# A change to a kernel

A Trainium2 kernel in raw Bass. Each change is traced through the code before it is run; then its result is given, and at the end why.

## The inputs

From the reference program:

~~~python
D_MODEL = 1024
BATCH = 1
SEQ = 256
DEPTH = 2
CTX_LEN = 256
GRID_W = 64
N_EVEN = (DEPTH + 1) // 2
N_ODD = DEPTH // 2
N_MOD = 9
D_FF = 2816
EPS = 1e-6
DA_HEADS = 4
DA_HD = 64
DA_VD = 2 * DA_HD
ML_HEADS = 4
ML_QK = 64
ML_V = 128
ML_CONV = 3
GLA_HEADS = 4
GLA_K = 128
GLA_V = 256
GLA_RANK = 16
GLA_TAU = 16.0
CHUNK = 64
Q_BLOCK = 128
ROPE_BASE = 10000.0
ROPE_AXIS = DA_HD // 2
EVEN_SPLITS = (DA_HEADS * 2 * DA_HD, DA_HEADS * 2 * DA_HD, DA_HEADS * DA_VD,
               2 * ML_HEADS * ML_QK, ML_HEADS * ML_V, ML_HEADS * ML_V, 4 * ML_HEADS)
EVEN_IN = sum(EVEN_SPLITS)
ODD_SPLITS = (GLA_HEADS * GLA_K, GLA_HEADS * GLA_K, GLA_HEADS * GLA_V, GLA_HEADS * GLA_V, 2 * GLA_RANK)
ODD_IN = sum(ODD_SPLITS)
_first_inputs = first_inputs
_narrow_inputs = first_inputs
N_MIXERS = 3
ROPE_THETA = 10000.0
LN_EPS = 1e-5
RMS_EPS = 1e-6
D_FF_2 = 4 * D_MODEL
MLA_HEADS = 8
MLA_Q_RANK = 512
MLA_KV_RANK = 256
MLA_NOPE = 128
MLA_ROPE = 64
MLA_V = 128
NA_HEADS = 16
def setup_inputs(seed=0):
    out = dict(first_inputs(seed))
    for name, value in second_inputs(seed + 1).items():
        if name != "x":
            out[name + "_2"] = value
    return out
def setup_inputs(seed=0):
    import zlib
    import numpy as np
    out = dict(_drawn_inputs(seed))
    spreads = {}
    factors = {'mlstm_conv_b': 3.464,
     'mlstm_norm_g': 3.177,
     'mla_q_norm_2': 8.0,
     'mla_kv_norm_2': 8.0,
     'na_b_qkv_2': 8.0,
     'na_rpb_2': 8.0}
    for name, (base, spread) in spreads.items():
        noise = np.random.default_rng([zlib.crc32(name.encode()), seed]).standard_normal(out[name].shape)
        drawn = base * np.exp(spread * noise) if base else spread * noise
        out[name] = jnp.asarray(drawn.astype(out[name].dtype))
    for name, factor in factors.items():
        out[name] = (out[name] * factor).astype(out[name].dtype)
    return out
~~~

## The kernel

This version passes the check below. Parts that the changes do not touch are left out, as marked.

~~~python
import math
from contextlib import ExitStack
import numpy as np
import concourse.bass as bass
from concourse import mybir
from concourse.alu_op_type import AluOpType as ALU
F32 = mybir.dt.float32
F32R = mybir.dt.float32r
BF16 = mybir.dt.bfloat16
ACT = mybir.ActivationFunctionType
AX = mybir.AxisListType
P = 128
# ... lines 13 to 17 left out
TT = T // P
# ... lines 19 to 24 left out
SLAB = 1024
RAWS, HIGHS = 8, 6
ADA_SLOTS = 6
HD = 64
# ... lines 29 to 32 left out
CTX, LAT = slice(0, NC_TOK), slice(NC_TOK, T)
STREAMS = ((0, CTX), (1, LAT))
GLA_CHUNK = 64
def constant_table():
    parts, at, n = [], {}, 0
# ... lines 38 to 42 left out
        at[name] = (n, n + a.shape[1])
# ... lines 44 to 56 left out
    masks = []
# ... lines 58 to 76 left out
    at, n = {}, 0
    for name, w in SMALL:
        at[name] = (n, n + w)
# ... lines 80 to 97 left out
def slabs(w, k_tiles):
    K, N = w.shape
    cols = SLAB // k_tiles
# ... lines 101 to 110 left out
    n_up, out, at, done = len(up) // len(down), [], 0, 0
# ... lines 112 to 126 left out
SIZES = {"ffn00": (8, 7, 7), "ffn01": (8, 7, 7), "ffn10": (8, 7, 7), "ffn11": (8, 7, 7), "cmlp0": (8, 8, 8, 8), "mlp0": (8, 8, 8, 8), "mlp1": (32,)}
# ... lines 128 to 193 left out
CTX_PART, LAT_PART, BOTH = 0, 1, 2
COLS = (CTX, LAT, slice(0, T))
# ... lines 196 to 235 left out
EVEN_Q, EVEN_K, EVEN_GATES, EVEN_MQK, EVEN_OP, EVEN_V, EVEN_WT = 0, 4, 8, 9, 13, 17, (25, 29)
# ... lines 237 to 243 left out
N_CHUNKS = NX_TOK // GLA_CHUNK
# ... lines 245 to 309 left out
def even_keys(u):
    return NC_TOK if u < 8 else T
# ... lines 312 to 319 left out
def skewed(n, names, more=lambda u: ()):
    for turn in turns(n, names, more):
        yield from turn
def turns(n, names, more=lambda u: ()):
    rest = []
    for i in range(n + len(names) - 1):
        now, due = [], [r.pop(0) for r in rest if r]
        for k in range(len(names) - 1, -1, -1):
            if 0 <= i - k < n:
                if names[k]:
                    now.append((names[k], i - k) if isinstance(names[k], str) else (*names[k], i - k))
                if k == len(names) - 1:
                    now += due
                    rest.append(list(more(i - k)))
        yield now
    while any(rest):
        yield [r.pop(0) for r in rest if r]
# ... lines 337 to 369 left out
    bank, n = ring.next(), SIZES[f][c]
# ... lines 371 to 390 left out
        last = c == len(sizes) - 1
# ... lines 392 to 399 left out
def ada_pieces(f, body, lead=()):
    _, first, n, _ = FFN[f]
    over, at = len(body) - 6 - len(lead), 0
    for i, piece in enumerate(body):
        cut = next((j for j, step in enumerate(piece) if step[0] in ("hidden_low", "done")), len(piece))
        steps = list(piece[:cut])
# ... lines 406 to 414 left out
        yield steps + list(piece[cut:])
def out_piece(name, k, half, p, ring):
    bank = ring.next()
# ... lines 418 to 431 left out
    bank = ring.next()
# ... lines 433 to 451 left out
        bank = ring.next()
        banks = (None, bank) if t else (bank, None)
        for at in range(0, k_slabs, n):
            yield [(kind, name, g, half, i, first + i, banks) for kind in ("tm", "tm_copy") for i in range(at, at + n)] + [
                ("done", first + i) for i in range(at, at + n) if t]
def in_groups(steps, sizes):
    steps, out = list(steps), []
# ... lines 459 to 483 left out
def beside(units, pieces):
    late = []
    for turn, first in units:
        yield from turn
# ... lines 488 to 496 left out
def apart(units, name):
    for turn in units:
        yield [s for s in turn if s[0] != name], [s for s in turn if s[0] == name]
def even_steps():
    ring = Ring(0, 6)
    yield from fm_pieces("even_gates", ring)[1][0]
    mv = list(tm_pieces("even_mv", ring))
    yield from weave(mv, [[("conv", 0)], [("conv", 1)], [("conv", 2)], [("conv", 3)], [("forget", 0)], [("forget", 1)]])
# ... lines 505 to 509 left out
    pieces = [fm_piece("even_qk", j, p, ring) for j in range(3, 8) for p in (0, 1)] + list(tm_pieces("even_v", ring))
    pieces += [fm_piece("even_mo", j, p, ring) for j in range(4) for p in (0, 1)]
    more = lambda u: ((("weigh", "ml", u // 2),) if u % 2 else ())
    units = list(apart(turns(16, ("ml_weights", "ml_normalise", "ml_combine", "ml_turn"), more), "ml_weights"))
    extra = [[] for _ in units]
    for j, at in enumerate((1, 2, 3, 4, 6, 8, 10, 12)):
        extra[at] = [("rope", "even", j, 6)]
    for w in range(7):
        extra[13 + w] = extra[13 + w] + [("add_squares", "ml", w)] + [("sum_squares", "ml", w - 1)] * (w > 0)
# ... lines 519 to 525 stand in the diff
        extra[at] = extra[at] + [("add_squares", "da", w)]
        if w < 7:
            extra[at + 1] = extra[at + 1] + [("sum_squares", "da", w)]
    extra[0] = [("sum_squares", "ml", 6), ("add_squares", "ml", 7)]
    extra[1], extra[2] = [("sum_squares", "ml", 7), ("even_stat", "ml", BOTH)], [("even_rstd", "ml", BOTH)]
    extra[8] = extra[8] + [("even_put", "ml", BOTH, j) for j in (0, 1)]
# ... lines 532 to 536 left out
    units = [(turn + extra[i], first) for i, (turn, first) in enumerate(units)]
# ... lines 538 to 543 left out
    yield from beside(units[:9], pieces)
    assert not pieces
    yield "scales", "n02"
    yield from beside(units[9:], outs)
# ... lines 548 to 553 left out
def even_spread(kind, p, j, ring):
    bank = ring.next()
    heads = (2 * j, 2 * j + 1) if kind == "da" else (j,)
    return [("spread", kind, p, j, bank)] + [("even_norm", kind, p, hd, bank) for hd in heads]
def gla_steps(hd):
    out = hd > 0
    more = hd + 1 < 4
    tag = ("gla", hd - 1)
    yield [("gla_keys", hd)] + [("gla_out", hd - 1)] * out + [("gla_decay0", hd + 1, 1, 3)] * more
    yield [("gla_scores", hd)] + [("gla_square", hd - 1)] * out + [("gla_decay1", hd + 1)] * more
    yield [("gla_state", hd), ("gla_inner", hd)] + [("gla_sum", hd - 1)] * out + [("gla_decay2", hd + 1)] * more
    yield [("gla_chunk", hd, 0)] + [("mean", tag, LAT_PART)] * out + [("gla_decay3", hd + 1)] * more
    yield [("gla_chunk", hd, 1)] + [("gla_factors", hd + 1)] * more
    yield [("gla_chunk", hd, 2)] + [("swish", hd - 1), ("gla_norm", hd - 1)] * out
    yield [("gla_chunk", hd, 3)]
def odd_steps():
# ... lines 570 to 573 left out
    yield from weave(fm_pieces("odd_q", first)[1] + list(tm_pieces("odd_tm", first, 0)), groups)
    ring = Ring(4, 2)
    r = fm_pieces("odd_r", ring)[1]
    pieces = list(tm_pieces("odd_tm", ring, 1)) + r[:4] + [None, r[4], None, r[5], None, r[6], None, r[7], None, None]
# ... lines 578 to 580 left out
    units = [([s for s in step if s[0] not in late], [s for s in step if s[0] in late]) for step in steps]
    yield from beside(units[:21], pieces)
    yield from beside(units[21:], outs)
# ... lines 584 to 596 left out
        bank = ring.next()
# ... lines 598 to 600 left out
        bank = ring.next()
        yield [("uk", p, i, t, bank), ("uk_copy", p, i, t, bank), *([("done", SLAB0[of(p, f"mla_uk{i}")])] if t == 3 else [])]
def pair_turns(kind, n, per):
    for i in range(n + 3):
        turn = []
        if i > 2 and (i - 2) % per == 0:
            turn += [("weigh", kind, 2 * ((i - 2) // per) - 2), ("weigh", kind, 2 * ((i - 2) // per) - 1)]
        if 0 <= i - 2 < n:
            turn.append((f"{kind}_turn", i - 2))
        if 0 <= i - 1 < n:
            turn.append((f"{kind}_normalise", i - 1))
        if i > 2 and (i - 2) % per == 0:
            turn += [("weigh_put", kind, 2 * ((i - 2) // per) - 2), ("weigh_put", kind, 2 * ((i - 2) // per) - 1)]
        yield turn, [(f"{kind}_scores", i)] if i < n else []
# ... lines 615 to 622 left out
def mla_front(p, ring, fill):
    kv, q = of(p, "mla_kv"), of(p, "mla_q")
    square, add = (lambda tag, k: ("small_square", tag, k)), (lambda tag, k: ("small_sum", tag, k))
    groups = [[square(kv, 0), square(kv, 1)],
              [add(kv, 0), add(kv, 1), square(q, 0), square(q, 1)],
              [("mean", kv, p), add(q, 0), add(q, 1), square(q, 2), square(q, 3)],
              [add(q, 2), add(q, 3), ("mla_norm", kv, 0), ("mla_norm", kv, 1)] + [("rope", "mla_k", 0, 7)] * (p == LAT_PART),
              [("mean", q, p)], []]
    yield from filled(groups, fill)
    uk, v = list(uk_pieces(p, 0, ring)), list(tm_pieces(of(p, "mla_v0"), ring))
# ... lines 633 to 640 left out
    ropes = [[("rope", "mla_q", j, 6 + j % 2)] for j in range(4)] if p == LAT_PART else [[]] * 4
    yield from weave(ropes, q0)
def mla_own(p, ring):
    q2, q3, uk = uq_pieces(p, 2, ring), uq_pieces(p, 3, ring), uk_pieces(p, 1, ring)
    return [next(which) for which in (q2, uk, q2, uk, q3, q3, uk, uk)] + list(tm_pieces(of(p, "mla_v1"), ring))
def mla_units(p):
    return list(pair_turns(of(p, "mla"), 8, 2))
def na_steps(ring):
# ... lines 649 to 658 left out
    units = list(pair_turns("na", 16, 2))
    for t in range(1, 8):
        if t > 1:
            units[2 * t - 4][0].append(("na_rpb", t))
        units[2 * t - 1][0].append(("na_bias", t))
    yield from beside(units[:18], pieces)
    last, _ = units[18]
# ... lines 666 to 803 left out
def beside_mlp0():
# ... lines 805 to 807 left out
    pieces = body[:13] + list(ada_pieces("mlp0", body[13:]))
# ... lines 809 to 821 left out
def places():
    order_of = [step[1] for step in order() if step[0] == "done"]
    assert sorted(order_of) == list(range(N_SLABS))
    at = [0] * N_SLABS
    for i, s in enumerate(order_of):
        at[s] = i
# ... lines 828 to 847 left out
        self.sem, self.value, self.at = sem, 0, {}
SIGNALS = (
    "inputs", "ones", *(f"tokens{i}" for i in range(DT // 2)), *(f"raw{i}" for i in range(RAWS)), "cond", "cond_col", *(f"{n}{i}" for n in ("ada", "ada_first") for i in range(ADA_SLOTS)), "ml_masks",
    "gla_gate", "ctx2", "na_bv", *(f"rpb{i}" for i in range(4)), "stored",
    "gemm", "summed", "swapped", "gates_turned", "scored", "turned", "weighed", "squares_added", "g_spread",
# ... lines 853 to 857 left out
    "conv_act", "conv_dve", "conv_out", "out_gate", "maxed", "exped", "turn_copy", "recip", "first_scaled", "combined",
# ... lines 859 to 861 left out
    "uq_out", "uk_out", "weights", "na_bias", "na_biased",
# ... lines 863 to 870 left out
        self.m, self.do, self.passed = m, engine, {}
    def wait_ge(self, name, key):
        if self.m.counting:
            return
        signal = self.m.signals[name]
        value = signal.at[key]
        if self.passed.get(name, 0) < value:
            self.passed[name] = value
            self.do.wait_ge(signal.sem, value)
    def mark(self, name, *keys, step=1):
        signal = self.m.signals[name]
        signal.value += step
        if self.m.counting:
            for key in keys:
                signal.at[key] = signal.value
        return signal.sem, step
class Model:
    def __init__(self, nc, stack, w, out):
# ... lines 889 to 892 left out
        sb = self.sb
# ... lines 894 to 907 left out
        self.neg_lam = sb("neg_lam", (P, 4))
        self.cols = [sb(f"cols{i}", (P, 8)) for i in range(6)]
        with ExitStack() as own:
            self.low = [sb(f"split_low{i}", (P, SLAB), F32R, own=own) for i in range(RAWS)]
        self.raw = [sb(f"raw{i}", (P, SLAB)) for i in range(RAWS)]
        self.high = [sb(f"split_high{i}", (P, SLAB), F32R) for i in range(HIGHS)]
        self.temp = [sb(f"temp{i}", (P, T)) for i in range(6)]
        self.acc = self.temp[5]
        self.squares = [sb(f"square{i}", (P, T)) for i in range(2)]
        self.ada_col = sb("ada_col", (P, 12, 2))
        self.cond_col = sb("cond_col", (P, 2 * DT))
        self.bank = [stack.enter_context(nc.psum_tensor(f"bank{i}", [P, 512], F32)) for i in range(8)]
        self.ada, self.cond, self.hidden, self.hidden_low, self.big = {}, {}, {}, {}, {}
        for f in ("ffn00", "ffn01", "ffn10", "mlp1"):
            with ExitStack() as own:
                self.feed_forward_memory(f, own)
        with ExitStack() as own:
            self.big["even"] = self.sb("even_big", (P, 35, T), own=own)
            self.masks = self.sb("ml_masks", (P, 2 * 3 * P), own=own)
# ... lines 927 to 969 left out
    def sb(self, name, shape, dtype=F32, own=None):
        return (own or self.stack).enter_context(self.nc.sbuf_tensor(f"sb_{name}", list(shape), dtype))
    def C(self, name, rows=P):
        a, b = self.c_at[name]
        return self.const[0:rows, a:b]
# ... lines 975 to 980 left out
        at = self.tokens_by(stage, first)
# ... lines 982 to 999 left out
        at = self.na_wt[c] if kind == "na" else self.mla_own[p][:, MLA_WT[c]:MLA_WT[c] + TT, :]
        return at[:, 0:n, :]
    def weighed(self, hd):
        return self.bank[6][:, hd % 2 * NX_TOK:(hd % 2 + 1) * NX_TOK]
    def scales_of(self, tag):
        return self.scales_c if tag in OF_CTX else self.scales
    def gates_of(self, stage):
# ... lines 1007 to 1012 stand in the diff
    return name if name == "na_q" else name.split("_")[0].removeprefix("c")
def part_of_tag(tag):
    return CTX_PART if tag[0] == "c" else LAT_PART
def chunk_of(f, h):
    return max(c for c in range(len(SIZES[f])) if chunk_at(f, c) <= h)
# ... lines 1018 to 1035 left out
    n, last = H_LAST_FIRST.get(tag, (0, None))
# ... lines 1037 to 1044 left out
def sync_program(m, sp):
    do, w = sp.do, m.w
# ... lines 1047 to 1054 left out
    def fetch(s):
        if s >= RAWS:
            sp.wait_ge("gemm", s - RAWS)
        do.dma_start(m.raw[s % RAWS][:, :], w["weights"][s, :, :]).then_inc(*sp.mark(f"raw{s % RAWS}", s, step=16))
# ... lines 1059 to 1067 left out
    def ml_masks():
        sp.wait_ge(*REGION["even"])
        do.dma_start(m.masks[:, :], w["ml_masks"]).then_inc(*sp.mark("ml_masks", "all", step=16))
# ... lines 1071 to 1110 left out
    at = ADA_FIRST.index(n) if n in ADA_FIRST else n
    if at >= ADA_SLOTS:
        before = (ADA_FIRST[at - ADA_SLOTS] if at - ADA_SLOTS < len(ADA_FIRST) else at - ADA_SLOTS)
# ... lines 1114 to 1117 left out
def pool_program(m, pool):
    do = pool.do
# ... lines 1120 to 1122 left out
    def add_up(kind, tag, k, p, new, other):
# ... lines 1124 to 1126 left out
        if tag == "cln01":
            pool.wait_ge("turned", ("mla", 7, 1))
        if tag == "n02":
            pool.wait_ge("turned", ("da", 14))
# ... lines 1131 to 1145 left out
    def rope(which, j, bank):
        x, tmp = rope_tile(m, which, j), rope_temp(m, which, j)
        pool.wait_ge("swapped", (which, j))
        do.tensor_tensor(x, x, m.C("cos"), ALU.mult).then_inc(*pool.mark("rope_cos", (which, j)))
        pool.wait_ge("rope_sin", (which, j))
        pool.wait_ge("rope_cos", (which, j))
        do.tensor_tensor(x, x, tmp, ALU.add).then_inc(*pool.mark("roped", (which, j)))
# ... lines 1153 to 1162 stand in the diff
    def even_norm(kind, p, j, bank):
        if kind == "da":
            return
        y = m.big["even"][:, EVEN_ML_Y[j], :]
        pool.wait_ge("out_gate", j)
# ... lines 1168 to 1177 left out
                pool.wait_ge("factor_act", ("kd", hd, d, p))
                do.tensor_tensor(kd, kd, m.big["odd"][:, ODD_K + hd, COLS[p]], ALU.mult).then_inc(*pool.mark("factor_pool", (hd, d)))
    def plain(tag, k, p):
        if p not in PLAIN[tag][1]:
            return
# ... lines 1183 to 1189 stand in the diff
            work[name](*args)
def rope_temp(m, which, j):
    if which == "even":
        return m.squares[j % 2][:, COLS[j // 2 % 2]]
    return m.temp[j + 1 if which == "mla_q" else 0][:, 0:NX_TOK]
# ... lines 1195 to 1211 left out
def scalar_program(m, act):
    do, identity = act.do, ACT.Identity
# ... lines 1214 to 1246 left out
    def square_of(i, src, cols, key, busy):
        if squares_busy[i]:
            act.wait_ge(*squares_busy[i])
        do.activation(m.squares[i][:, cols], src, ACT.Square).then_inc(*act.mark("squared", key))
# ... lines 1251 to 1259 left out
    def scaled(tag, k, p):
# ... lines 1261 to 1263 left out
        do.activation(m.hh[:, k, COLS[p]], m.temp[k % 5][:, COLS[p]], identity,
                      bias=m.mods[:, first + shift * DT + k, p:p + 1]).then_inc(*act.mark("h_high", (tag, k, p)))
    def plain(tag, k, p):
# ... lines 1267 to 1271 left out
        do.activation(m.temp[k % 5][:, COLS[p]], m.x[:, k, COLS[p]], identity, scale=m.scales_of(tag)[:, k, p:p + 1],
# ... lines 1273 to 1276 left out
    def plain_put(tag, k, p):
        act.wait_ge("plain", (tag, k, p))
        put_high(tag, k, p, m.temp[k % 5][:, COLS[p]])
# ... lines 1280 to 1297 left out
        i, before = h % n_hidden(f), h - n_hidden(f)
# ... lines 1299 to 1303 left out
    def fm(name, j, p, bank):
# ... lines 1305 to 1307 left out
        more = {"bias": m.S("na_b", 8 + j, 1)} if stage == "na" else {}
        if name == "even_qk" and j < 4:
            more = {"scale": HD ** -0.5}
        src = m.bank[bank][:, :] if p == BOTH else m.bank[bank][:, 0:NC_TOK]
        act.wait_ge("gemm", ("fm", name, j, p))
        do.activation(m.fm_tile(stage, FM[name][0][j], p), src, identity, **more).then_inc(
# ... lines 1314 to 1322 left out
    def forget(n):
        rows = m.rows
        if n == 0:
            act.wait_ge("fm_act", "even_gates")
            do.activation(rows(1), m.big["even"][32:40, EVEN_GATES, :], identity).then_inc(*act.mark("gate_act", "apart"))
            act.wait_ge("gate_act", "apart")
# ... lines 1329 to 1339 left out
    def lam():
        act.wait_ge("lambda_dve", "sums")
        do.activation(m.cols[5][:, 2:4], m.cols[5][:, 0:2], ACT.Exp).then_inc(*act.mark("lambda_act", "exp"))
    def conv(j):
        x, y = m.big["even"][:, EVEN_MQK + j, :], m.big["even"][:, EVEN_WT[0] + j, :]
        wait_for_tile(act, "even_mqk", j)
        do.activation(y, x, identity, scale=m.S("conv_w", 4 + j, 1), bias=m.S("conv_b", j, 1)).then_inc(*act.mark("conv_act", j))
# ... lines 1347 to 1353 left out
    def da_scores(u):
        n, col = even_keys(u), m.cols[u % 6]
        for c in range(2):
            act.wait_ge("maxed", ("da", u, c))
            act.wait_ge("turned", ("da", u - 3) if u >= 3 else ("ml", (15, 13, 14)[u]))
            do.activation(m.temp[2 * (u % 3) + c][:, 0:n], m.bank[(2 * u + c) % 3][:, 0:n], ACT.Exp, bias=col[:, c:c + 1],
                          accum_out=col[:, 2 + c:3 + c]).then_inc(*act.mark("exped", ("da", u, c)))
    def turn_copy(kind, u, w_t, qt, nk, bank, busy):
        act.wait_ge("turned", (kind, u))
        if busy is not None:
            act.wait_ge("weighed", busy)
        do.activation(w_t[:, 0:nk, qt * P:(qt + 1) * P], bank[:, 0:nk * P].rearrange("p (k n) -> p k n", k=nk), identity).then_inc(
# ... lines 1366 to 1373 left out
        at = EVEN_WT[w % 2]
# ... lines 1375 to 1393 left out
    def ml_weights(u):
        (_, hd, qt), n = even_unit(u), even_keys(u)
        for d in range(2):
# ... lines 1397 to 1399 left out
            if n == T:
                do.activation(t[:, CTX], m.bank[d][:, CTX], ACT.Exp, bias=floor).then_inc(*act.mark("exped", ("ml", u, d)))
            do.activation(t[:, n - NX_TOK:n], t[:, n - NX_TOK:n], ACT.Exp, bias=floor).then_inc(*act.mark("exped", ("ml", u, d)))
# ... lines 1403 to 1436 left out
    def gla_factors(hd):
        inv_tau = 1.0 / 16.0
        for d in range(2):
# ... lines 1440 to 1447 left out
            for p, cols in enumerate((CTX, LAT)):
                do.activation(gla_kd(m, hd, d, p), exc[:, cols], ACT.Exp, scale=inv_tau).then_inc(*act.mark("factor_act", ("kd", hd, d, p)))
# ... lines 1450 to 1454 left out
            do.activation(m.cols[(2 * hd + d) % 6][:, 0:4], ends, ACT.Exp, scale=inv_tau).then_inc(*act.mark("factor_act", ("dec", hd, d)))
# ... lines 1456 to 1477 left out
        first, at = (MLA_QC, 0) if tag.endswith("mla_q") else (MLA_KC, 4)
# ... lines 1479 to 1484 left out
    def pair_scores(kind, u, n):
        col = m.cols[u % 6]
        for c in range(2):
            act.wait_ge("maxed", (kind, u, c))
            if u >= 3:
                act.wait_ge("turned", (kind, u - 3, c))
            do.activation(m.temp[2 * (u % 3) + c][:, 0:n], m.bank[(2 * u + c) % 3][:, 0:n], ACT.Exp, bias=col[:, c:c + 1],
                          accum_out=col[:, 2 + c:3 + c]).then_inc(*act.mark("exped", (kind, u, c)))
# ... lines 1493 to 1498 left out
    def pair_turn(kind, u, p, nk):
        pair, qi = divmod(u, 2)
        for c in range(2):
            act.wait_ge("turned", (kind, u, c))
            if pair:
                act.wait_ge("weighed", (kind, 2 * pair - 2 + c))
            do.activation(m.weights_t(kind, p, c, nk)[:, :, qi * P:(qi + 1) * P],
                          m.bank[(3, 7)[c]][:, 0:nk * P].rearrange("p (k n) -> p k n", k=nk), identity).then_inc(
# ... lines 1507 to 1547 left out
def vector_program(m, dve):
    do = dve.do
# ... lines 1550 to 1705 left out
    def mult(f, h, p, bank):
        temp = m.temp[h % 2][:, COLS[p]]
# ... lines 1708 to 1710 left out
        do.tensor_tensor(temp, temp, src, ALU.mult).then_inc(*dve.mark("hidden_raw", (f, h, p)))
    def relu(f, h, p, bank):
        temp = m.hidden_temp(f, h, p)
        src = m.bank[bank][:, :] if p == BOTH else m.bank[bank][:, 0:NC_TOK]
        dve.wait_ge("relu", (f, h, p))
        do.tensor_tensor(temp, temp, src, ALU.mult).then_inc(*dve.mark("relu_squared", (f, h, p)))
    def hidden_low(f, h, p):
        i, cols = h % n_hidden(f), m.hidden_cols(f, p)
        dve.wait_ge("hidden_high", (f, h, p))
        do.tensor_tensor(m.hidden_low[f][i][:, cols], m.hidden_temp(f, h, p), m.hidden[f][i][:, cols].bitcast(F32),
# ... lines 1721 to 1745 left out
    def tm(name, g, half, i, s, banks):
# ... lines 1747 to 1749 left out
        cols = slice(g * 512, (g + 1) * 512)
        for t in range(2):
# ... lines 1752 to 1754 left out
            dst = m.vals(stage, first)[tt][:, cols]
            if stage == "na":
                dve.wait_ge("gemm", ("tm", name, g, tt))
                dve.wait_ge("na_bv", "all")
                do.tensor_tensor(dst, bank[:, :], m.bv[:, cols], ALU.add).then_inc(*dve.mark("tm_dve", (name, g, tt)))
# ... lines 1760 to 1762 left out
    def forget(n):
        rows, tot = m.rows, m.neg_lam[0:8, 2:3]
        isb, isf, one = m.C("is_bwd", 8), m.C("is_fwd", 8), m.C("ones")[0:8, 0:1]
# ... lines 1766 to 1805 left out
    def lam():
        l, col, tmp = (lambda j: m.S("lambda", j * HD, HD)), m.cols[5], m.fcol
        for j in range(2):
# ... lines 1809 to 1813 left out
            do.tensor_reduce(col[:, j:j + 1], here, AX.X, ALU.add).then_inc(*dve.mark("lambda_dve", ("sum", j), "sums"))
        dve.wait_ge("lambda_act", "exp")
        do.tensor_tensor(col[:, 4:5], col[:, 3:4], col[:, 2:3], ALU.subtract).then_inc(*dve.mark("lambda_dve", "less"))
        dve.wait_ge("lambda_dve", "less")
        do.tensor_scalar(m.neg_lam[:, 0:1], col[:, 4:5], -LAM_INIT, None, ALU.add).then_inc(*dve.mark("lambda_dve", "lambda"))
        do.tensor_scalar(m.neg_lam[:, 1:2], m.S("diff_norm_g"), 1.0 - LAM_INIT, None, ALU.mult).then_inc(*dve.mark("lambda_dve", "all"))
    def rope(which, j, bank):
# ... lines 1821 to 1823 left out
        do.tensor_tensor(rope_temp(m, which, j), m.bank[bank][:, 0:NX_TOK], m.C("sin"), ALU.mult).then_inc(
            *dve.mark("rope_sin", (which, j)))
    def conv(j):
# ... lines 1827 to 1836 left out
    def da_scores(u):
        n, col = even_keys(u), m.cols[u % 6]
        for c in range(2):
            dve.wait_ge("scored", ("da", u, c))
            do.tensor_reduce(col[:, c:c + 1], m.bank[(2 * u + c) % 3][:, 0:n], AX.X, ALU.max, negate=True).then_inc(
                *dve.mark("maxed", ("da", u, c)))
    def da_normalise(u):
        col = m.cols[u % 6]
        dve.wait_ge("exped", ("da", u, 1))
        do.reciprocal(col[:, 4:6], col[:, 2:4]).then_inc(*dve.mark("recip", ("da", u, "both")))
# ... lines 1847 to 1859 stand in the diff
        dve.wait_ge("h_low", ("n01", DT - 1))
        dve.wait_ge("lambda_dve", "all")
        for d in range(2):
            t, at = m.temp[2 * (u % 3) + d], 3 * P * d + (1 - qt % 2) * P
            dve.wait_ge("g_spread", (u // 2, d))
            if u >= 3:
                dve.wait_ge("turned", ("ml", u - 3))
            do.tensor_tensor(t[:, n - NX_TOK:n], m.bank[d][:, n - NX_TOK:n], m.masks[:, at:at + NX_TOK], ALU.add).then_inc(
                *dve.mark("ml_masked", (u, d)))
    def ml_normalise(u):
        (_, hd, qt), n, col = even_unit(u), even_keys(u), m.cols[u % 6]
        floor = m.floor[:, qt * 8:(qt + 1) * 8].rearrange("p (d h) -> p h d", d=2)[:, hd, :]
        dve.wait_ge("scored", ("ml", u))
        for d in range(2):
            t = m.temp[2 * (u % 3) + d][:, 0:n]
            dve.wait_ge("exped", ("ml", u, d))
            do.scalar_tensor_tensor(t, m.bank[2][:, 0:n], HD ** -0.5, t, ALU.mult, ALU.mult, accum_out=col[:, 4 + d:5 + d]).then_inc(
                *dve.mark("ml_weighted", u))
        dve.wait_ge("ml_weighted", u)
        do.scalar_tensor_tensor(col[:, 6:8], col[:, 4:6], -1.0, col[:, 4:6], ALU.mult, ALU.max).then_inc(*dve.mark("ml_den", (u, 0)))
        dve.wait_ge("ml_den", (u, 0))
        dve.wait_ge("floor_act", "exp")
        do.tensor_tensor(col[:, 6:8], col[:, 6:8], floor, ALU.max).then_inc(*dve.mark("ml_den", (u, 1)))
        dve.wait_ge("ml_den", (u, 1))
        do.reciprocal(col[:, 6:8], col[:, 6:8]).then_inc(*dve.mark("recip", ("ml", u)))
    def ml_combine(u):
        combine("ml", u, m.cols[u % 6][:, 7:8])
# ... lines 1887 to 1894 left out
    def even_norm(kind, p, j, bank):
# ... lines 1896 to 1934 left out
    def gla_scores(hd):
        for d in range(2):
            a_t = m.temp[4 + d][:, 256:512]
# ... lines 1938 to 1940 left out
            for tile in range(2):
                do.tensor_tensor(a_t[:, tile * P:(tile + 1) * P], m.bank[2 * d + 1][:, tile * P:(tile + 1) * P], m.C(f"gla_mask{d}"),
                                 ALU.mult).then_inc(*dve.mark("inner_masked", (hd, d, tile)))
    def gla_state(hd):
        for d in range(2):
# ... lines 1946 to 1948 left out
            do.tensor_copy(m.temp[4 + d][:, 0:256], m.bank[2 * d][:, 0:256]).then_inc(*dve.mark("state_dve", (hd, d, -1)))
    def gla_chunk(hd, n):
        if n == N_CHUNKS - 1:
            return
        for d in range(2):
            c, state, col = n if d == 0 else N_CHUNKS - 1 - n, m.temp[4 + d][:, 0:256], m.cols[(2 * hd + d) % 6]
            dve.wait_ge("factor_act", ("dec", hd, d))
            dve.wait_ge("chunk_out", (hd, d, n))
            do.scalar_tensor_tensor(state, state, col[:, c:c + 1], m.bank[chunk_bank(d, n)][:, 0:256], ALU.mult, ALU.add).then_inc(
# ... lines 1958 to 1973 left out
        first, at, gain = (MLA_QC, 0, "q_norm") if tag.endswith("mla_q") else (MLA_KC, 4, "kv_norm")
# ... lines 1975 to 1981 left out
    def pair_max(kind, u, n):
        col = m.cols[u % 6]
        for c in range(2):
            dve.wait_ge("na_biased" if kind == "na" else "scored", (kind, u, c))
            do.tensor_reduce(col[:, c:c + 1], m.bank[(2 * u + c) % 3][:, 0:n], AX.X, ALU.max, negate=True).then_inc(
# ... lines 1987 to 1991 left out
    def na_bias(pair):
        mask = m.C("na_mask").rearrange("p (o n) -> p o n", o=1).broadcast_to([P, NA_REL, GRID_W])
# ... lines 1994 to 2001 left out
        at = (2 - 2 * (u % 2)) * GRID_W
# ... lines 2003 to 2009 left out
    def pair_normalise(kind, u, n):
        col = m.cols[u % 6]
        dve.wait_ge("exped", (kind, u, 1))
        do.reciprocal(col[:, 4:6], col[:, 2:4]).then_inc(*dve.mark("recip", (kind, u)))
        dve.wait_ge("recip", (kind, u))
        for c in range(2):
            temp = m.temp[2 * (u % 3) + c][:, 0:n]
            do.tensor_scalar(temp, temp, col[:, 4 + c:5 + c], None, ALU.mult).then_inc(*dve.mark("weights", (kind, u, c)))
# ... lines 2018 to 2032 left out
        for k in ks:
            x = m.x[:, k, LAT]
            do.scalar_tensor_tensor(x, x, m.S("final_g", k, 1), spread("final", LAT_PART), ALU.mult, ALU.mult).then_inc(
                *dve.mark("x_final", k))
    work = {"split_low": split_low, "ada": ada, "mods": mods, "scales": scales, "gates": gates, "mean": mean, "rstd": reciprocal, "scaled": scaled,
# ... lines 2038 to 2044 stand in the diff
            "gla_norm": gla_norm, "mla_norm": mla_norm, "uk_copy": uk_copy, "cmla_scores": cmla_scores, "mla_scores": mla_scores,
            "cmla_normalise": cmla_normalise, "mla_normalise": mla_normalise, "na_scores": na_scores,
            "na_normalise": na_normalise, "na_bias": na_bias, "weigh_put": weigh_put, "final_norm": final_norm}
    for name, *args in schedule():
        if name in work:
# ... lines 2050 to 2055 left out
def tensor_program(m, pe):
    do = pe.do
    read = {}
    def free(bank):
        if bank in read:
            pe.wait_ge(*read[bank])
# ... lines 2062 to 2072 left out
    def h_product(bank, tag, s, p):
        free(bank)
# ... lines 2075 to 2077 left out
    def rstd_spread(tag, p):
        pe.wait_ge("rstd", (tag, p))
        for j in range(NC_TOK // P):
            last = do.matmul(m.bank[6 + p][:, j * P:(j + 1) * P], m.stat[:, 2 * p + j:2 * p + j + 1].broadcast_to([P, P]), m.C("ident"),
                             start=True, stop=True)
        last.then_inc(*pe.mark("rstd_spread", (tag, p)))
        read[6 + p] = ("x_final", DT - 1) if tag == "final" else ("scaled" if tag in NORMS else "ln_scaled", (tag, DT - 1, p))
    def warm(bank, n):
        pe.wait_ge("inputs", "all")
        free(bank)
        for _ in range(n):
            do.matmul(m.bank[bank][:, 0:NX_TOK], m.C("ones"), m.C("cos"), start=True, stop=True)
    def ada_block(n):
# ... lines 2091 to 2097 left out
        read[5] = "mods", 0
    def first_square(tag, k):
# ... lines 2100 to 2103 left out
        read[6] = "mean", (tag, BOTH)
    def sum_of_squares(tag, p):
        pe.wait_ge("added", ("square", tag, DT - 1, p))
        free(6 + p)
        for j in range(NC_TOK // P):
            last = do.matmul(m.bank[6 + p][:, NC_TOK + j:NC_TOK + j + 1], m.acc[:, COLS[p]][:, j * P:(j + 1) * P], m.C("ones")[:, 0:1],
                             start=True, stop=True)
        last.then_inc(*pe.mark("summed", (tag, p)))
        read[6 + p] = "mean", (tag, p)
    def near_sum(tag, p):
        pe.wait_ge("near_added", (tag, NEAR - 1, p))
        free(6 + p)
        do.matmul(m.bank[6 + p][:, 0:NC_TOK], m.C("ones"), m.rstd[:, COLS[p]], start=True, stop=True).then_inc(
            *pe.mark("summed", ("near", tag, p)))
        read[6 + p] = "centred", (tag, DT - 1, p)
    def near_sums(tag, p):
        less = m.rstd[:, COLS[p]]
        pe.wait_ge("less_added", (tag, DT - 1, p))
        free(6 + p)
        for j in range(NC_TOK // P):
            at = NC_TOK + 2 + j
            do.matmul(m.bank[6 + p][:, at:at + 1], less[:, j * P:(j + 1) * P], m.C("ones")[:, 0:1], start=True, stop=True)
        pe.wait_ge("last_added", (tag, p))
        for j in range(NC_TOK // P):
            at = NC_TOK + j
            last = do.matmul(m.bank[6 + p][:, at:at + 1], m.acc[:, COLS[p]][:, j * P:(j + 1) * P], m.C("ones")[:, 0:1], start=True, stop=True)
        last.then_inc(*pe.mark("summed", (tag, p)))
        read[6 + p] = "mean", (tag, p)
        free(LESS_BANK)
        do.matmul(m.bank[LESS_BANK][:, 0:NC_TOK], m.C("ones"), less, start=True, stop=True).then_inc(*pe.mark("summed", ("spread", tag, p)))
        read[LESS_BANK] = "centred", ("all", tag, DT - 1, p)
    def mean_sum(tag, p):
        pe.wait_ge("added", ("x", tag, DT - 1, p))
        free(6 + p)
        do.matmul(m.bank[6 + p][:, 0:NC_TOK], m.C("ones"), m.acc[:, COLS[p]], start=True, stop=True).then_inc(
            *pe.mark("summed", ("mean", tag, p)))
        read[6 + p] = "centred", (tag, DT - 1, p)
    def small_sum(tag, k):
        tiles, bank = SUMS[tag][0], sums_bank(tag)
        cols, p = (CTX, LAT_PART) if tag[0] == "gla" else (COLS[part_of_tag(tag)], part_of_tag(tag))
        if k == 0:
            free(bank)
        pe.wait_ge("squared", (tag, k))
        do.matmul(m.bank[bank][:, 0:NC_TOK], m.C("ones"), m.squares[k % 2][:, cols], start=k == 0, stop=k == tiles - 1).then_inc(
            *pe.mark("summed", (tag, k)))
        read[bank] = "mean", (tag, p)
    def up(f, h, ab, p, bank):
        s = PLACE[up_slab(f, h, ab)]
        h_product(bank, H_OF[f], s, p).then_inc(*pe.mark("gemm", ("up", f, h, ab, p), s))
        read[bank] = ("relu_squared" if n_up(f) == 1 else "hidden_raw" if ab else "silu"), (f, h, p)
    def down(f, c, k, p, bank, at):
        n, cols = SIZES[f][c], m.hidden_cols(f, p)
        if at == 0:
            free(bank)
        for t in range(at, min(at + 8, n)):
# ... lines 2159 to 2163 left out
            last = products(m.bank[bank][:, 0:T if p == BOTH else NC_TOK], [
                (None, *columns_of(s, b % 8), m.hidden[f][i][:, cols], m.hidden_low[f][i][:, cols])],
# ... lines 2166 to 2171 left out
        read[bank] = "x_new", ("x", f, c, k, p)
    def fm(name, j, p, bank):
        s = PLACE[fm_slab(name, j)]
        h_product(bank, H_OF[name], s, p).then_inc(*pe.mark("gemm", ("fm", name, j, p), s))
        read[bank] = fm_signal(name, j), (name, j, p)
    def out(name, k, half, p, bank):
        halves, tag = OUT_HALVES.get(name), H_OF[name]
        keys = [("x", name, k, half, p), *(("out", name, k, half, part) for part in STREAMS_OF[p])]
        if halves:
            s, first = PLACE[SLAB0[name] + 4 * half + k // 2], halves[half]
            free(bank)
# ... lines 2183 to 2192 left out
        read[bank] = "x_new", ("x", name, k, half, p)
    def tm(name, g, half, i, s, banks):
        stage, (_, first, k_slabs, _), s = stage_of(name), TM[name], PLACE[s]
        pe.wait_ge("split_low", s)
        for t in range(2):
# ... lines 2198 to 2201 left out
            if i == 0:
                free(bank)
# ... lines 2204 to 2209 left out
            if i == k_slabs - 1:
                last.then_inc(*pe.mark("gemm", ("tm", name, g, tt), s))
                read[bank] = "tm_dve" if stage == "na" or t == 0 else "tm_act", (name, g, tt)
# ... lines 2213 to 2218 left out
    def forget(n):
        if n < 2:
            return
        free(7)
        pe.wait_ge("gate_dve", "max")
        for i, r in enumerate((1, 3)):
            for tt in range(TT):
                last = do.transpose(m.bank[7][:, (TT * i + tt) * 8:(TT * i + tt + 1) * 8], m.rows(r)[:, tt * P:(tt + 1) * P],
                                    m.C("ident")[0:8, 0:8])
        last.then_inc(*pe.mark("gates_turned", "all"))
        read[7] = "fcol", "copy"
    def rope(which, j, bank):
# ... lines 2231 to 2236 left out
        free(bank)
        do.matmul(m.bank[bank][:, 0:NX_TOK], m.C("swap"), rope_tile(m, which, j), start=True, stop=True).then_inc(
            *pe.mark("swapped", (which, j)))
        read[bank] = "rope_sin", (which, j)
    def da_scores(u):
        (_, hd, qt), n = even_unit(u), even_keys(u)
        pe.wait_ge("roped", ("even", 7))
        for c in range(2):
            bank, rows = (2 * u + c) % 3, slice(HD * c, HD * c + HD)
            free(bank)
            do.matmul(m.bank[bank][:, 0:n], m.big["even"][rows, EVEN_Q + hd, qt * P:(qt + 1) * P],
                      m.big["even"][rows, EVEN_K + hd, 0:n], start=True, stop=True).then_inc(*pe.mark("scored", ("da", u, c)))
            read[bank] = "exped", ("da", u, c)
    def turn(kind, u, bank, temp, n):
        nk = n // P
        free(bank)
        for kt in range(nk):
            last = do.transpose(m.bank[bank][:, kt * P:(kt + 1) * P], temp[:, kt * P:(kt + 1) * P], m.C("ident"))
# ... lines 2255 to 2262 stand in the diff
    def pair_turn(kind, u, n):
        for c in range(2):
            bank = (3, 7)[c]
            pe.wait_ge("weights", (kind, u, c))
            free(bank)
            for kt in range(n // P):
                last = do.transpose(m.bank[bank][:, kt * P:(kt + 1) * P], m.temp[2 * (u % 3) + c][:, kt * P:(kt + 1) * P], m.C("ident"))
            last.then_inc(*pe.mark("turned", (kind, u, c)))
            read[bank] = "turn_copy", (kind, u, c)
# ... lines 2272 to 2277 left out
    def na_weigh(pair):
# ... lines 2279 to 2281 left out
        free(6)
        for c in range(2):
            pe.wait_ge("turn_copy", ("na", 2 * pair + 1, c))
        for kt in range(TT):
            for c in range(2):
                hd = 2 * pair + c
                last = do.matmul(m.bank[6][HD * c:HD * c + HD, 0:NX_TOK], vals[kt][:, hd * HD:(hd + 1) * HD],
                                 wt[c][:, kt, :], start=kt == 0, stop=kt == TT - 1)
        last.then_inc(*pe.mark("weighed", ("na", 2 * pair), ("na", 2 * pair + 1)))
        read[6] = "h_low", ("na_y", pair, CTX_PART)
    def mla_weigh(kind, hd):
        p, nk = (CTX_PART, 2) if kind == "cmla" else (LAT_PART, TT)
        vals, wt = m.vals("mla", MLA_V), m.weights_t(kind, p, hd % 2, nk)
        pe.wait_ge("turn_copy", (kind, 2 * (hd // 2) + 1, hd % 2))
# ... lines 2296 to 2298 left out
        if hd % 2 == 0:
            free(6)
        for kt in range(nk):
            last = do.matmul(m.weighed(hd), vals[kt][:, hd * P:(hd + 1) * P], wt[:, kt, :], start=kt == 0, stop=kt == nk - 1)
        last.then_inc(*pe.mark("weighed", (kind, hd)))
        read[6] = "h_low", (of(p, "mla_y"), hd, p)
    def weigh(kind, hd):
# ... lines 2306 to 2313 left out
        pe.wait_ge("turn_copy", (kind, 2 * w + 1))
        wait_for_tm({"da": "even_v", "ml": "even_mv"}[kind])
        col, at, nk = {"da": 0, "ml": 512}[kind], EVEN_WT[w % 2], even_keys(2 * w) // P
        free(6)
        vals = m.vals("even", EVEN_V)
        for kt in range(nk):
            last = do.matmul(m.bank[6][:, COLS[p]], vals[kt][:, col + hd * P:col + (hd + 1) * P], m.big["even"][:, at + kt, COLS[p]],
                             start=kt == 0, stop=kt == nk - 1)
        last.then_inc(*pe.mark("weighed", (kind, w)))
        read[6] = "weigh_copy", (kind, w)
    def sum_squares(kind, w):
        p, hd = even_part(w)
        if w == 0 or (kind, w) == ("da", 4):
            free(7)
        pe.wait_ge("squared", ("even", kind, w))
        do.matmul(m.bank[7][0:8, COLS[p]], m.C("row_of")[:, 8 * hd:8 * hd + 8], m.squares[w % 2][:, COLS[p]], start=hd == 0, stop=hd == 3).then_inc(
            *pe.mark("squares_added", (kind, w)))
        read[7] = "even_mean", (kind, p if kind == "da" else BOTH)
    def ml_weights(u):
        (_, hd, qt), n = even_unit(u), even_keys(u)
        base = HD * (hd % 2)
        if u % 2 == 0:
            pe.wait_ge("gate_dve", "g")
            for d in range(2):
                row = 4 * d + hd
                free(d)
                do.matmul(m.bank[d][:, 0:n], m.C("ident")[0:8, row:row + 1].broadcast_to([8, P]), m.rows(0)[:, 0:n], start=True,
                          stop=True).then_inc(*pe.mark("g_spread", (u // 2, d)))
                read[d] = "exped", ("ml", u + 1, d)
        pe.wait_ge("conv_out", 3)
        free(2)
# ... lines 2345 to 2347 left out
        read[2] = "ml_weighted", u
    def spread(kind, p, j, bank):
# ... lines 2350 to 2352 left out
        free(bank)
        for i, hd in enumerate(heads):
            last = do.matmul(m.bank[bank][:, i * n:(i + 1) * n], m.C("ident")[0:8, hd:hd + 1].broadcast_to([8, P]), m.rows(0)[:, COLS[p]],
                             start=True, stop=True)
        last.then_inc(*pe.mark("spread", (kind, p, j)))
        read[bank] = "even_scaled", (kind, p, heads[-1])
    def gla_decay0(hd, *banks):
        pe.wait_ge("gla_gate", "all")
        pe.wait_ge("fm_act", "odd_rank")
        for d in range(2):
            free(banks[d])
            do.matmul(m.bank[banks[d]][:, :], m.gate_w[32 * d:32 * d + 16, hd * P:(hd + 1) * P], m.big["odd"][32 * d:32 * d + 16, ODD_RANK, :],
                      start=True, stop=True).then_inc(*pe.mark("decay_in", (hd, d)))
            read[banks[d]] = "decay_act", (0, hd, d)
    def gla_keys(hd):
        for d in range(2):
            pe.wait_ge("factor_pool", (hd, d))
            free(2 * d)
            for tt in range(TT):
                kd = gla_kd(m, hd, d, tt // 2)
                last = do.transpose(m.bank[2 * d][:, tt * P:(tt + 1) * P], kd[:, tt % 2 * P:(tt % 2 + 1) * P], m.C("ident"))
            last.then_inc(*pe.mark("keys_turned", (hd, d)))
            read[2 * d] = "keys_copy", (hd, d)
    def v(hd, tt, lo, n, p0=0, pn=P):
        return m.vals("odd", ODD_V)[tt][p0:p0 + pn, hd * 256 + lo:hd * 256 + lo + n]
    def gla_scores(hd):
        for d in range(2):
            bank = 2 * d + 1
            pe.wait_ge("factor_dve", ("k", hd, d))
            free(bank)
# ... lines 2383 to 2386 left out
            read[bank] = "inner_masked", (hd, d, 1)
    def gla_state(hd):
        wait_for_tm("odd_tm", hd // 2)
        for d in range(2):
            pe.wait_ge("keys_copy", (hd, d))
            free(2 * d)
# ... lines 2393 to 2395 left out
            read[2 * d] = "state_dve", (hd, d, -1)
    def add_to_out(out, a, b, start=False):
        return do.matmul(out, a, b, start=start, stop=True, skip_group_check=True)
    def gla_inner(hd):
        o = m.bank[6 + hd % 2]
        free(6 + hd % 2)
        for d in range(2):
            a_t = m.temp[4 + d][:, 256:512]
# ... lines 2404 to 2409 left out
    def gla_chunk(hd, n):
        at = [n, N_CHUNKS - 1 - n]
        o = m.bank[6 + hd % 2]
        if n < N_CHUNKS - 1:
            for d, c in enumerate(at):
                free(chunk_bank(d, n))
            for d, c in enumerate(at):
# ... lines 2417 to 2419 left out
                read[bank] = "state_dve", (hd, d, n)
        for d, c in enumerate(at):
            state = m.temp[4 + d]
# ... lines 2423 to 2427 left out
        read[6 + hd % 2] = "gla_copy", (hd, 1)
# ... lines 2429 to 2437 left out
        read[bank] = "uq_out", (p, 2 * i + t)
# ... lines 2439 to 2444 left out
        read[bank] = "uk_out", (p, 4 * i + t)
# ... lines 2446 to 2520 left out
~~~

## The check

Each version is built for the chip and then run in the instruction-level simulator with its race detector on. The run must end, and the outputs must be finite and agree with the reference within bounds. A version can fail by a data race, a semaphore race, a deadlock, NaN or inf, wrong values, a read of memory that it has not written, or a refusal by the build. The simulator fills memory that was never written with NaN and refuses most reads of bytes that still belong to an earlier tile.

## Change 1, to the kernel above

~~~diff
--- before.py
+++ after.py
@@ -519,7 +519,7 @@
     units = [(turn + extra[i], first) for i, (turn, first) in enumerate(units)]
     yield from beside(units, pieces)
     more = lambda u: ((("weigh", "da", u // 2),) if u % 2 else ())
-    units = list(apart(turns(16, ("da_scores", "da_normalise", "da_combine", "da_turn"), more), "da_scores"))
+    units = list(apart(turns(16, ("da_scores", "da_normalise", None, "da_turn"), more), "da_scores"))
     extra = [[] for _ in units]
     for w in range(8):
         at = 2 * w + 6 - (w % 4 == 3)
@@ -1007,6 +1007,9 @@
         return self.gates_c if stage in OF_CTX else self.gates
     def hidden_temp(self, f, h, p):
         return self.ctx_temp[h % 2][:, :] if f == "cmlp0" else self.temp[h % 2][:, COLS[p]]
+    def da_diag(self, u, c):
+        at = (2 * (u % 3) + c) * P
+        return self.masks[:, at:at + P]
     def junk(self, s):
         return self.temp[2 + s][:, :].bitcast(BF16)
 def stage_of(name):
@@ -1153,10 +1156,6 @@
     def first_scaled(kind, u, coef):
         pair, n = m.temp[2 * (u % 3)], even_keys(u)
         do.tensor_scalar(pair[:, 0:n], pair[:, 0:n], coef, None, ALU.mult).then_inc(*pool.mark("first_scaled", (kind, u)))
-    def da_normalise(u):
-        pool.wait_ge("exped", ("da", u, 1))
-        pool.wait_ge("recip", ("da", u))
-        first_scaled("da", u, m.cols[u % 6][:, 4:5])
     def ml_normalise(u):
         pool.wait_ge("recip", ("ml", u))
         first_scaled("ml", u, m.cols[u % 6][:, 6:7])
@@ -1183,7 +1182,7 @@
         pool.wait_ge("plain", (tag, k, p))
         do.tensor_scalar(m.x[:, k, COLS[p]], m.x[:, k, COLS[p]], ALPHA, None, ALU.mult).then_inc(*pool.mark("x_scaled", (tag, k, p)))
     work = {"ada": ada, "square": square, "add_mean": add_mean, "centre": centre, "near_centre": near_centre,
-            "rope": rope, "da_normalise": da_normalise, "ml_normalise": ml_normalise, "even_norm": even_norm,
+            "rope": rope, "ml_normalise": ml_normalise, "even_norm": even_norm,
             "gla_decay3": gla_decay3, "gla_factors": gla_factors, "plain": plain}
     for name, *args in schedule():
         if name in work:
@@ -1847,13 +1846,17 @@
         dve.wait_ge("recip", ("da", u, "both"))
         dve.wait_ge("lambda_dve", "all")
         do.tensor_tensor(col[:, 5:6], col[:, 5:6], m.neg_lam[:, 0:1], ALU.mult).then_inc(*dve.mark("recip", ("da", u)))
+        dve.wait_ge("recip", ("da", u))
+        if u >= 3:
+            dve.wait_ge("turned", ("da", u - 3))
+        for c in range(2):
+            do.tensor_scalar(m.da_diag(u, c), m.C("ident"), col[:, 4 + c:5 + c], None, ALU.mult).then_inc(
+                *dve.mark("weights", ("da", u, c)))
     def combine(kind, u, coef):
         pair, n = m.temp[2 * (u % 3):2 * (u % 3) + 2], even_keys(u)
         dve.wait_ge("first_scaled", (kind, u))
         do.scalar_tensor_tensor(pair[0][:, 0:n], pair[1][:, 0:n], coef, pair[0][:, 0:n], ALU.mult, ALU.add).then_inc(
             *dve.mark("combined", (kind, u)))
-    def da_combine(u):
-        combine("da", u, m.cols[u % 6][:, 5:6])
     def ml_weights(u):
         (_, hd, qt), n = even_unit(u), even_keys(u)
         dve.wait_ge("ml_masks", "all")
@@ -2038,7 +2041,7 @@
             "put_low": put_low, "plain_put": plain_put, "centre": centre, "layer_norm": layer_norm,
             "near_add": near_add, "near_centre": near_centre, "near_mean": near_mean, "near_norm": near_norm, "mult": mult, "relu": relu,
             "hidden_low": hidden_low, "add": add, "fm_copy": fm, "tm_copy": tm, "forget": forget, "lambda": lam,
-            "rope": rope, "conv": conv, "da_scores": da_scores, "da_normalise": da_normalise, "da_combine": da_combine,
+            "rope": rope, "conv": conv, "da_scores": da_scores, "da_normalise": da_normalise,
             "ml_weights": ml_weights, "ml_normalise": ml_normalise, "ml_combine": ml_combine, "even_stat": even_stat, "even_rstd": even_rstd,
             "even_norm": even_norm, "even_put": even_put, "gla_decay1": gla_decay1, "gla_decay2": gla_decay2, "gla_decay3": gla_decay3,
             "gla_factors": gla_factors, "gla_scores": gla_scores, "gla_state": gla_state, "gla_chunk": gla_chunk,
@@ -2255,8 +2258,17 @@
         last.then_inc(*pe.mark("turned", (kind, u)))
         read[bank] = "turn_copy", (kind, u)
     def da_turn(u):
-        pe.wait_ge("combined", ("da", u))
-        turn("da", u, 3, m.temp[2 * (u % 3)], even_keys(u))
+        nk = even_keys(u) // P
+        free(3)
+        for c in range(2):
+            pe.wait_ge("exped", ("da", u, c))
+            pe.wait_ge("weights", ("da", u, c))
+        for kt in range(nk):
+            for c in range(2):
+                last = do.matmul(m.bank[3][:, kt * P:(kt + 1) * P], m.temp[2 * (u % 3) + c][:, kt * P:(kt + 1) * P], m.da_diag(u, c),
+                                 start=c == 0, stop=c == 1)
+        last.then_inc(*pe.mark("turned", ("da", u)))
+        read[3] = "turn_copy", ("da", u)
     def ml_turn(u):
         pe.wait_ge("combined", ("ml", u))
         turn("ml", u, 3, m.temp[2 * (u % 3)], even_keys(u))
~~~

### Trace

1. The hunks, in order.
 - Step list: the third stage of the `da` pipeline becomes `None`.
 - Model: `da_diag(u, c)` is a view of `m.masks`, columns `(2*(u%3)+c)*128` and up.
 - Pool: `da_normalise` goes, with its waits on `exped` and `recip`. Its `work` entry goes too.
 - Vector: `da_normalise` writes two diagonals and marks `weights`. `da_combine` and its `work` entry go.
 - Tensor: `da_turn` swaps transposes of `temp` for pairs of fp32 matmuls into bank 3, waiting on `exped` and `weights`.

2. Schedule. `turns` has `if names[k]:`, so `None` adds no step, and the four-stage skew stays. Turn i carries `da_turn(i-3)`, `da_normalise(i-1)`, `da_scores(i)`. Turn 0 has only scores 0. Turn 9 has turn 6, normalise 8, scores 9. Turn 18 has turn 15 and nothing earlier. The list still has 16+4-1 = 19 turns, so `extra` and `units[:9]` keep their indices. `apart` splits on `da_scores`, which is unchanged.

3. Extent. `m.masks` is `(P, 2 * 3 * P)`, 768 fp32 columns. The highest diagonal is u%3 = 2, c = 1: `at` = 5*128 = 640, ending at 768. The six slots fill it exactly. It is fp32 SBUF, as are `ident` and `temp`.

4. Arithmetic. The old result was `temp0*col4 + temp1*col5`, then transposed. The new one is `lhsT.T @ rhs` with `lhsT` = `temp[:, kt*P:(kt+1)*P]` (query by key) and `rhs` = diag(col) (query by query). Its output [k, q] is temp[q, k]*col[q], summed over c = 0 and 1. That is the same matrix, already key by query. Column 5 has been multiplied by `neg_lam` before the diagonals are built, so the sign and lambda are included.

5. PSUM flags. For n = 256, nk = 2; for n = 512, nk = 4, and 4*128 fp32 columns are one 2 KiB bank. The order is kt0 c0 (start), kt0 c1 (accumulate), kt1 c0 (start), and so on. Does the start at kt1 damage kt0? The Trainium skill (PSUM) says `first_mm` clears the bits over the bank, not the data. The kt0 sum is finished by then, so it survives. The c1 matmul finds the bits of its columns set and adds.

6. Diagonals, read after write. The vector engine runs `reciprocal` into 4:6, then waits on `("da", u, "both")`, multiplies column 5 marking `("da", u)`, and now adds `dve.wait_ge("recip", ("da", u))`. Both scalar columns are therefore complete before `tensor_scalar` reads them. The VectorE page of the Trainium skill warns that same-engine reads need such a wait, and it is present. The tensor engine waits on `("da", u, c)` of `weights` for both c before the first matmul.

7. Diagonals, write after read. For u = 3 the slot is that of u = 0; `dve.wait_ge("turned", ("da", u - 3))` waits for `turned` 0, marked on the last matmul of that unit. The matmuls finish in program order, by the TensorE page, so all reads are over. For u = 15 it waits on 12. Does this wait close a cycle? Normalise 15 stands in turn 16 and `da_turn(12)` in turn 15; turn 12 needs `weights` 12 from turn 13 and `turn_copy` 11. Everything points backward.

8. First three units. Is the mask table still in use by `ml_weights` when u = 0 writes? Normalise 0 waits on `exped` of `("da", 0, 1)`. The scalar engine reached that only after `("ml", (15, 13, 14)[u])` of `turned`, which is ml 15. `ml_turn(15)` waits on `combined` 15, issued on the vector engine after `first_scaled`, which follows `recip` of ml 15, which needs `exped` of ml 15, after the last `ml_masked`. The last mask read is thus complete. The mask DMA was waited on by `ml_weights` itself. No printed step reads the masks as masks after that.

9. Score tiles. The exponentials of u go to `temp[2*(u%3)+c]`. `da_turn` waits on `exped` for both c. Unit u+3 overwrites the pair only after `turned` u. Dropping the Pool scaling and the vector combine removes writers in between, so no other order is needed. `n02` on Pool keeps its own `turned` 14, and 14 is the last unit on temps 4 and 5, which include `m.acc`. The cols slot of u is rewritten by the maxima of u+6 on the vector engine, after `scored` u+6. The tensor engine reads `m.big`, diagonals and temps, not cols, so only vector reads of cols 4 and 5 are left; `da_scores` u+6 in the scalar engine waits for `turned` u+3, long after these.

10. Bank 3. `free(3)` waits on the recorded reader: ml 15's `turn_copy` for u = 0, then `("da", u-1)`. `read[3]` is set anew. The scalar `turn_copy` still waits on `("da", u)` of `turned`. Scores use banks 0 to 2 as before.

11. Semaphores. `weights` is an existing signal. The printed markers are all on the vector engine (`pair_normalise` and the new lines), two per unit, so 32 more increments come before the mla ones; keys resolve in the counting pass. `combined` and `first_scaled` keep only ml keys. A reader of a `da` key in unprinted lines would fail; no printed line has one.

12. Lifetime of the mask bytes. They are now live until `da_turn(15)`, where they used to be free after ml 15. `m.masks` comes from the same `own` stack as `even_big`, so other regions reuse the bytes. Tenants that depend on the even output come after `weighed` of da 7, which needs `turn_copy` 15 and so `turned` 15. The region gate of an early DMA into those bytes stands in left-out lines, and the printed lines give no such write.

13. Operands. Fp32 matmul from SBUF into fp32 PSUM, 128 moving columns, all starting at partition 0, is legal. `tensor_scalar` with a [P, 1] scalar is already used by `pair_normalise`.

14. Weighing. No fault follows from the printed lines. The riskiest access is the reuse of `m.masks`: its first write is closed by the `turned` ml 15 chain, its recycling by `turned` u-3. What stays open is a tenant of those bytes gated earlier than the end of the da units. The forecast is a pass.

Verdict before the run: it passes the check (chance of passing: 82 in 100).

### Result

The version passed the check. It also gave the right result on a Trainium2 chip.

## Why change 1 passed

A near version was refused by the build:

~~~text
AssertionError: ran out of SBUF while allocating tensor sb_ml_masks (dt.float32[128, 768]); need 3072B, have 1824B (base=227520, top=229344)
  line 2527, in kernel: build_program(nc, w, out)
  line 2507, in build_program: m = Model(nc, stack, w, out)
  line 927, in __init__: self.masks = self.sb("ml_masks", (P, 2 * 3 * P), own=own)
  line 972, in sb: return (own or self.stack).enter_context(self.nc.sbuf_tensor(f"sb_{name}", list(shape), dtype))
~~~

From that version to this one:

~~~diff
--- before.py
+++ after.py
@@ -914,5 +914,4 @@
         self.temp = [sb(f"temp{i}", (P, T)) for i in range(6)]
         self.acc = self.temp[5]
-        self.diag = [[sb(f"diag{i}{c}", (P, P)) for c in range(2)] for i in range(3)]
         self.squares = [sb(f"square{i}", (P, T)) for i in range(2)]
         self.ada_col = sb("ada_col", (P, 12, 2))
@@ -1009,4 +1008,7 @@
     def hidden_temp(self, f, h, p):
         return self.ctx_temp[h % 2][:, :] if f == "cmlp0" else self.temp[h % 2][:, COLS[p]]
+    def da_diag(self, u, c):
+        at = (2 * (u % 3) + c) * P
+        return self.masks[:, at:at + P]
     def junk(self, s):
         return self.temp[2 + s][:, :].bitcast(BF16)
@@ -1849,5 +1851,5 @@
             dve.wait_ge("turned", ("da", u - 3))
         for c in range(2):
-            do.tensor_scalar(m.diag[u % 3][c][:, :], m.C("ident"), col[:, 4 + c:5 + c], None, ALU.mult).then_inc(
+            do.tensor_scalar(m.da_diag(u, c), m.C("ident"), col[:, 4 + c:5 + c], None, ALU.mult).then_inc(
                 *dve.mark("weights", ("da", u, c)))
     def combine(kind, u, coef):
@@ -2264,5 +2266,5 @@
         for kt in range(nk):
             for c in range(2):
-                last = do.matmul(m.bank[3][:, kt * P:(kt + 1) * P], m.temp[2 * (u % 3) + c][:, kt * P:(kt + 1) * P], m.diag[u % 3][c][:, :],
+                last = do.matmul(m.bank[3][:, kt * P:(kt + 1) * P], m.temp[2 * (u % 3) + c][:, kt * P:(kt + 1) * P], m.da_diag(u, c),
                                  start=c == 0, stop=c == 1)
         last.then_inc(*pe.mark("turned", ("da", u)))
~~~

The new diagonals need SBUF: 2 × 3 blocks of 128 × 4 = 512 bytes, 3072 bytes per partition. The near version allocated them with `self.diag = [[sb(f"diag{i}{c}", (P, P)) ...`. The build then refused `sb_ml_masks`, which needs 3072B, with 1824B left: 1248 bytes short. Without those tensors, 1824 + 3072 = 4896 bytes would remain and the masks fit. This version adds no tensor: `return self.masks[:, at:at + P]` covers the table exactly, its last block being columns 640 to 768. The deciding rule, that tensors live together must fit, comes from the message.

Sharing moves the risk to order. The first diagonal overwrites a mask, but `da_normalise(0)` waits for `exped` of da 0, which waits for `turned` of ml 15, which needs `combined` 15. That Vector instruction is issued after the last masked add and, through `first_scaled` and `recip`, depends on ml 15's weights. Later reuse is closed by `dve.wait_ge("turned", ("da", u - 3))`, and the Vector read of the scalars by `dve.wait_ge("recip", ("da", u))`. The near run proves only the space limit; the version without these waits was not run.

The product gives the transposed weighted sum, and each `start` clears bits, not finished data, as the Trainium skill's PSUM page states.

The trace in hindsight. The forecast was right. One count is false: step 2 gives the list 19 turns, but after the loop `while any(rest):` yields one more for the `weigh` of unit 15, so it has 20, and `extra[at]` with w = 7 does reach index 19. The count is the same before and after the change, so the step's conclusion that the indices hold stands. Steps 7 and 8 decided it: the mask table is dead before the first diagonal, and a slot is rewritten only after `turned` u-3. Step 3 counted the 768 columns but did not set the reuse against the space limit that the near message shows. Step 12 rested on left-out lines for later tenants of the mask bytes, and step 11 on the printed users of the signals; the pass shows no race and no missing key there in the simulator. The result on the chip was also right.

To carry over. When new scratch is laid over a constant table, check that its last block ends inside the table and that the first write waits for the table's last read. Check each slot's reuse against the completion of its reader.
